# A change to a kernel

A Trainium2 kernel in raw Bass. Each change is traced through the code before it is run; then its result is given, and at the end why.

## The inputs

From the reference program:

~~~python
D_MODEL = 1024
BATCH = 1
SEQ = 256
DEPTH = 2
GRID_W = 64
CTX_LEN = 256
D_MIX = 1024
HEAD_DIM = 64
EPS = 1e-6
A_GROUPS = 4
A_WIDTH = A_GROUPS * HEAD_DIM
CHUNK = 128
B_HEADS = 8
B_KV_HEADS = 2
B_GROUP = B_HEADS // B_KV_HEADS
B_WIDTH = B_HEADS * HEAD_DIM
B_KV_WIDTH = B_KV_HEADS * HEAD_DIM
Q_BLOCK = 128
ATTN_SCALE = HEAD_DIM ** -0.5
ROPE_THETA = 10000.0
HALF_ROT = HEAD_DIM // 2
ROPE_FREQS = HALF_ROT // 2
C_HEADS = 4
C_WIDTH = C_HEADS * HEAD_DIM
M_CHUNK = 128
F_BIAS_LO = 3.0
F_BIAS_HI = 6.0
SPLIT_SIZES = (A_WIDTH, A_WIDTH, A_WIDTH,
               B_WIDTH, B_KV_WIDTH, B_KV_WIDTH, B_WIDTH,
               C_WIDTH, C_WIDTH, C_WIDTH, C_WIDTH, C_WIDTH, 4 * C_HEADS)
D_IN = 3 * A_WIDTH + 2 * B_WIDTH + 2 * B_KV_WIDTH + 5 * C_WIDTH + 4 * C_HEADS
N_MIXERS = 2
N_A_LAYERS = (DEPTH + 1) // 2
N_B_LAYERS = DEPTH // 2
ATTN_SCALE_2 = HEAD_DIM ** -0.5
A_DILATED = ((128, 1), (512, 4), (2048, 16))
A_N_GROUPS = 3
B_HEADS_2 = D_MODEL // HEAD_DIM
def setup_inputs(seed=0):
    out = dict(first_inputs(seed))
    for name, value in second_inputs(seed + 1).items():
        if name != "x":
            out[name + "_2"] = value
    return out
def setup_inputs(seed=0):
    import zlib
    import numpy as np
    out = dict(_drawn_inputs(seed))
    spreads = {}
    factors = {'b_ada': 4.506,
     'g_norm': 5.502,
     'b_s': 8.0,
     'g_q': 8.0,
     'g_k': 8.0,
     'g_head': 8.0,
     'norm_mix_2': 8.0,
     'norm_ffn_2': 4.813,
     'rel_bias_2': 4.696,
     'a_q_norm_2': 8.0,
     'a_k_norm_2': 8.0,
     'b_f_bias_2': 8.0,
     'b_q_norm_2': 8.0,
     'b_k_norm_2': 8.0,
     'router_group_b_2': 7.751,
     'router_expert_b_2': 8.0}
    for name, (base, spread) in spreads.items():
        noise = np.random.default_rng([zlib.crc32(name.encode()), seed]).standard_normal(out[name].shape)
        drawn = base * np.exp(spread * noise) if base else spread * noise
        out[name] = __import__('jax').numpy.asarray(drawn.astype(out[name].dtype))
    for name, factor in factors.items():
        out[name] = (out[name] * factor).astype(out[name].dtype)
    return out
~~~

## The kernel

This version passes the check below. Parts that the changes do not touch are left out, as marked.

~~~python
from contextlib import ExitStack
import numpy as np
import concourse.bass as bass
from concourse import mybir
F32 = mybir.dt.float32
F32R = mybir.dt.float32r
ALU = mybir.AluOpType
ACT = mybir.ActivationFunctionType
AX = mybir.AxisListType
D = 1024
KB = D // 128
T = 4
LAT = (2, 3)
HD = 64
EPS = 1e-6
NEG = -1e30
ROWS_EARLY, ROWS_LATE = 6, 21
EARLY_BEFORE, LATE_BEFORE = 10, 20
X_BLOCK1, X_MOE = 6, (10, 14)
D_IN = 3344
AU, AV, AZ, BQ, BK, BV, BZ, CQ, CK, CV, CO, CZ, CG = 0, 256, 512, 768, 1280, 1408, 1536, 2048, 2304, 2560, 2816, 3072, 3328
RING = 6
SLOT = 2048
GELU = 0.7978845608028654
N_EXP = 16
CONV = 3
FF = 256
PLACES = ((0,), (0, 1), (1,), (1,))
SMALLEST, FIRST_SMALL = 3, 3
EXPERTS = [(s, e) for e in range(4) for s in (1, 0, 2, 3)]
MOE_UNITS = [(x, t) for x, (s, _) in enumerate(EXPERTS) for t in PLACES[s]]
MOE_ITEMS = [(0, 0), (0, 1)] + [it for x in range(1, N_EXP) for it in ((x, 0), (x, 1), (x - 1, 2))] + [(N_EXP - 1, 2)]
R_HOT, R_G16, R_LOGITS = 72, 192, 256
CHUNKS = [(3072, 3344), (1024, 1536), (512, 1024), (0, 512), (2048, 2560), (2560, 3072), (1536, 2048)]
CTX_LAST = [(3328, 3344), (1280, 1536), None, None, (2304, 2560), (2560, 2816), None]
CTX_PRODUCTS = [(3216, 3344)] + CTX_LAST[1:]
VC, VCC, VC2, VG, VNM, VNF, VBS = 0, 8, 16, 24, 40, 56, 72
NVA = 80
K_ID, K_J, K_U, K_L, K_MU, K_ML, K_ONE, K_COS, K_SIN, K_W4, K_EPS, K_D1, K_D2, K_D3, K_H, K_SIDES, K_SUM = \
    0, 128, 256, 384, 512, 640, 768, 896, 1024, 1152, 1156, 1157, 1165, 1168, 1192, 1208, 1210
NK = 1230
HANKEL = 384
DILATION = ((128, 1), (512, 4), (2048, 16))
MODS_BEHIND = ({0: (('ada', 0, 4),), 1: (('ada', 0, 5), ('ada', 1, 0)), 2: (('ada', 1, 1),), 3: (('ada', 1, 2), ('ada', 1, 3)), 4: (('ada', 1, 4), ('ada', 1, 5))},
               {1: (('ada2', 0, 4),), 2: (('ada2', 0, 5),)})
MODS_AHEAD_OF_OUTPUTS = 3
FIRST_MODS = (0, 2, 1, 3)
# ... lines 48 to 54 stand in the diff
SIDE_CHUNK = (6, 5)
EVICT_BY = ((0, 512, ACT.Gelu_apprx_tanh), (512, 768, ACT.Silu), (1536, 2048, ACT.Silu), (2816, 3072, ACT.Sigmoid), (3072, 3328, ACT.Silu))
def evict_parts(lo, hi):
    cuts = sorted({lo, hi} | {x for a, b, _ in EVICT_BY for x in (a, b) if lo < x < hi})
    return [(a, b, ([f for x, y, f in EVICT_BY if x <= a and b <= y] + [ACT.Copy])[0]) for a, b in zip(cuts, cuts[1:])]
def max_steps(group):
    t0, blocks, _ = group
    return [(t, a) for t in range(2) for a in range(2)] if blocks == 4 else [(None, a) for a in range(2)]
def ring_items():
    items = []
    def chunk(kind, layer, lo, hi):
        for half in range(2):
            items.append((kind, layer, lo, hi, half))
    for half in range(2):
        for c in FIRST_MODS[2 * half:2 * half + 2]:
            chunk("ada", 0, c * 512, c * 512 + 512)
        items.append(("win", 0, *CHUNKS[0], half))
    for n in range(len(CHUNKS)):
        if n + 1 < len(CHUNKS):
            items.append(("win", 0, *CHUNKS[n + 1], 0))
        for kind, layer, c in MODS_BEHIND[0].get(n, ()):
            chunk(kind, layer, c * 512, c * 512 + 512)
        if n + 1 < len(CHUNKS):
            items.append(("win", 0, *CHUNKS[n + 1], 1))
    for c in MODS_DURING[0]:
        chunk("ada2", 0, c * 512, c * 512 + 512)
    for n in range(2):
        chunk("wout", 0, n * 512, n * 512 + 512)
    chunk("ada2", 0, MODS_AHEAD_OF_OUTPUTS * 512, MODS_AHEAD_OF_OUTPUTS * 512 + 512)
    for n, (lo, hi) in enumerate(CHUNKS):
        chunk("win", 1, lo, hi)
        for kind, layer, c in MODS_BEHIND[1].get(n, ()):
            chunk(kind, layer, c * 512, c * 512 + 512)
    for c in MODS_DURING[1]:
        chunk("ada2", 0, c * 512, c * 512 + 512)
    for n in range(2):
        chunk("wout", 1, n * 512, n * 512 + 512)
    for half in range(2):
        for g in range(3):
            for part in range(3):
                lo = g * 3072 + part * 1024 + half * 512
                chunk("awin", 0, lo, lo + 512)
                if 3 * g + part in MODS_DILATED[half]:
                    layer, c = MODS_DILATED[half][3 * g + part]
                    chunk("ada2", layer, c * 512, c * 512 + 512)
        for c in MODS_BEHIND_DILATED[half]:
            chunk("ada2", 1, c * 512, c * 512 + 512)
    for half in range(2):
        for n in range(2):
            items.append(("awout", 0, n * 512, n * 512 + 512, half))
    items.append(("moe", 0))
    items.append(("bwf", 0))
    for c in range(6):
        chunk("bwin", 0, c * 512, c * 512 + 512)
        if c in MODS_FORGET:
            layer, ch = MODS_FORGET[c]
            chunk("ada2", layer, ch * 512, ch * 512 + 512)
    for half in range(2):
        for n in range(2):
            items.append(("bwout", 0, n * 512, n * 512 + 512, half))
    items.append(("moe", 1))
    return items
def build(nc, A, out):
    es = ExitStack()
    with es:
# ... lines 120 to 180 left out
        WB = [split(f"WB_{i}", 2048, at).rearrange("p (c s n) -> p c s n", c=2, s=2)
              for i, at in enumerate((gr_at, pt_at + 4 * 1024))]
# ... lines 183 to 190 left out
        ps = es.enter_context(nc.psum_tensor("ps", [128, 4096], F32))[:, :]
        hankel = nc.dram_tensor("hankel", [2, 3, 48, HANKEL], F32).ap()
        def bank(b, lo=0, hi=512):
            return ps[:, b * 512 + lo:b * 512 + hi]
# ... lines 195 to 221 left out
        def S(name):
            if name not in sem:
                sem[name] = es.enter_context(nc.semaphore(name))
            return sem[name]
# ... lines 226 to 229 left out
        for name in ("const_in", "rows_in", "rows_late", "x_in", "oh_in", "chain_dve", "chain_act", "pe_freed", "dve_freed",
                     "vec_T", "vec_cols", "silu_e", "silu_done", "ada_sums", "ada_cols", "mods_done",
# ... lines 232 to 246 left out
            def at(self, name):
                return self.n.get(name, 0)
# ... lines 249 to 252 left out
        for n, it in enumerate(flat):
# ... lines 254 to 259 left out
        for n, it in enumerate(flat):
            per_slot[n % RING] += 2 if it[0] == "moe" and it[3] < 2 else 1
            fills.append(per_slot[n % RING])
        def dma_item(sp, n):
# ... lines 264 to 268 left out
            else:
                kind, layer, lo, hi, half = it
                w = A[{"ada": "w_ada", "ada2": "w_ada_2", "win": "w_in", "wout": "w_out", "awin": "a_w_in_2",
# ... lines 272 to 277 left out
        for n, it in enumerate(flat):
            kind = it[0]
            if kind == "ada":
# ... lines 281 to 283 left out
            if kind == "ada2":
# ... lines 285 to 327 left out
        ADA_ORDER = [(0, ch) for ch in FIRST_MODS] + [it[1:] for n in range(7) for it in MODS_BEHIND[0].get(n, ())]
        def ada_index(l, ch):
            return ADA_ORDER.index((l, ch))
# ... lines 331 to 367 left out
        def _(sp):
# ... lines 369 to 381 left out
            def late_rows():
# ... lines 383 to 391 left out
                for a, name in enumerate(("a_q_norm_2", "a_k_norm_2", "b_q_norm_2", "b_k_norm_2")):
# ... lines 393 to 397 left out
            while n < len(flat):
# ... lines 399 to 417 left out
                if part < 2:
                    d4 = slot(n).rearrange("p (k w n) -> p k w n", k=4, w=2)
                    for w, name in enumerate(("w_gate_2", "w_up_2")):
# ... lines 421 to 464 left out
        def released_block(q):
            ch, k = q // 8, q % 8
            return ("b_used", 7 * ch + k + 1) if k < 7 else ("proj", mixer_units(ch))
        def mixer_units(ch):
            first = "awin" if ch < 18 else "bwin"
            at = [m for m, it in enumerate(flat) if it[0] == first][0]
            return units_at[at] + 2 * (ch if ch < 18 else ch - 18)
# ... lines 472 to 486 left out
        ident_r, causal, both = rounded[:, 0:128], [rounded[:, 128:256], rounded[:, 256:384]], rounded[:, 384:400]
# ... lines 488 to 498 left out
        def row_steps(l):
            return [(g, t, a) for g, group in enumerate(GROUPS[l]) for t, a in max_steps(group)]
# ... lines 501 to 507 left out
        def forget_chunks():
            return [(kind, 1024 * a + 512 * h, (FQT[:, 4 * h:4 * h + 4, :], FKT[:, 4 * h:4 * h + 4, :],
                                                 FV[:, :, h, 64:1088].rearrange("p t (h n) -> p t h n", h=8)[:, :, :, 0:64])[a])
                    for a, kind in enumerate("qkv") for h in range(2)]
# ... lines 512 to 541 left out
        def act_block2(act, c, link, norm, transposed_rows, evict, from_dve, rstd_small, exponentials, row_sums, row_logs, gate_rows_out, s_):
# ... lines 543 to 563 left out
            def qkv(item_kind, chunks, first, gain, beside=None):
# ... lines 565 to 582 left out
                for n, (kind, _, dst) in enumerate(chunks):
# ... lines 584 to 625 left out
            def forget_attention():
                for p in range(8):
                    row_sums(p, 8, NM2, RS2, [(i, lo, hi, 16 * i + 2 * p + t) for i in range(2)
                                              for t, (lo, hi) in enumerate(((0, 128), (128, 384)))])
                row_logs(RS2)
                gate_rows_out(1)
                for p in range(8):
                    x = exponentials(p, 384)
                    for i in range(2):
                        for b, cols in enumerate((slice(0, 256), slice(256, 384))):
# ... lines 636 to 651 left out
            def moe(i):
# ... lines 653 to 703 left out
                for x, (s, e) in enumerate(EXPERTS):
# ... lines 705 to 708 left out
                                      ).then_inc(S("moe_exp"), 1)
                    for u, n in us[:-1]:
                        gate(u, n)
                    u, n = us[-1]
                    if x + 1 < N_EXP:
                        high(MOE_ITEMS.index((x + 1, 1)), (0,))
                    if s == SMALLEST:
                        act.wait_ge(S("moe_gu"), n)
                        s_.activation(low_products(x), bank(u)[0:64, :], ACT.Copy).then_inc(S("moe_low"), 1)
                    else:
                        gate(u, n)
                    if x + 1 < N_EXP:
                        high(MOE_ITEMS.index((x + 1, 1)), (1,))
                    if s == SMALLEST:
                        act.wait_ge(S("moe_sum"), 4 * i + e + 1)
                        gate(u, n)
                    high(MOE_ITEMS.index((x, 2)))
                    for u, n in us:
                        act.wait_ge(S("moe_T"), n)
                        s_.activation(HP[:, 0, 256 * u:256 * u + 256], bank(u, 0, 256), ACT.Copy
                                      ).then_inc(S("moe_hT"), 1)
                    if x + 2 < N_EXP:
                        high(MOE_ITEMS.index((x + 2, 0)))
                    if x == FIRST_SMALL - 3:
                        act.wait_ge(S("x_lo"), 2 * i + 2)
                        link(s_.activation(XD[:, :, 0:64], XP[:, 1, :, 192:256].bitcast(F32), ACT.Copy))
                        s_.activation(XD[:, :, 64:128], XP[:, 0, :, 192:256].bitcast(F32), ACT.Copy).then_inc(S("x_small"), 1)
            transposed_rows(LAT, lambda s: A2[:, 0, 0, :], lambda s: M2[:, 0, 0:8], dst=XR)
            act.wait_ge(S("gains"), 1)
            entrance("awin", dilated_chunks(0), 0, 3)
            for half in range(2):
                qkv("awin", dilated_chunks(half), 9 * half, 0)
                dilated_attention(half)
            gate_rows_out(1)
            moe(0)
            norm(LAT, lambda s: A2[:, 1, 0, :], lambda s: M2[:, 1, 0:8], dst=XR)
            act.wait_ge(S("pv"), c.at("units"))
            entrance("bwin", forget_chunks(), 18, 5)
            for t in range(2):
                evict(FL[:, 16 * t:16 * t + 16], lambda b: b[:, 0:16])
            def log_sigmoid():
                act.wait_ge(S("lf_abs"), 1)
                link(s_.activation(BB[:, 0:32], BB[:, 0:32], ACT.Exp, scale=-1.0))
                s_.activation(BB[:, 0:32], BB[:, 0:32], ACT.Ln, bias=ones[:, 0:1]).then_inc(S("lf_ln"), 1)
            qkv("bwin", forget_chunks(), 18, 2, log_sigmoid)
            forget_attention()
            moe(1)
        def dve_block2(dve, c, invert_rstd, link, to, tt, ts, from_act, from_pe, ada_ops, feed_forward_scale, mods, norm, row_max, split_max, columns_of, out_proj, v):
            def split_x(n, half):
                dve.wait_ge(S("y_hi"), 2 * n + half - 1)
                ks = slice(4 * half, 4 * half + 4)
                tt(YP[:, 1, ks], XR[:, ks], YP[:, 0, ks].bitcast(F32), ALU.subtract).then_inc(S("y_lo"), 1)
            def low_of(item_kind, chunks, first, n, k):
                if n == len(chunks):
                    return
                q = 8 * (first + n) + k
                w, _ = block_weights(item_kind, 0, chunks, k, n)
                b = block_slot(q)
                dve.wait_ge(S("b_hi"), q + 1)
                tt(b[:, 1], w, b[:, 0].bitcast(F32), ALU.subtract).then_inc(S("b_lo"), 1)
            def entrance(item_kind, chunks, first, x):
                for half in range(2):
                    split_x(x, half)
                    for k in (2 * half, 2 * half + 1):
                        low_of(item_kind, chunks, first, 0, k)
            def qkv(item_kind, chunks, first, mod={}, beside={}):
# ... lines 775 to 783 stand in the diff
                        for t in range(2):
                            dve.wait_ge(S("evict"), c.up("evict"))
                            ins = v.reduce_sum(hs[:, 8 * t:8 * t + 8],
                                               Ef[:, 512 * t:512 * t + 512].rearrange("p (h d) -> p h d", h=8), AX.X)
                            if t == 0:
                                link(ins)
                        to("d2a", ins)
                    elif before:
                        c.up("evict", 2)
                    if n == len(chunks):
                        assert before == "v"
                        break
                    if n > 3 and n - 3 in mod:
                        columns_of("ada2", *mod[n - 3], bank(7, 0, 8) if item_kind == "bwin" else bank(6 + c.at("ada") % 2, 0, 8))
                    if n in mod:
                        ops = ada_ops("ada2", *mod[n])
                    low(n, 4)
                    low(n, 5)
                    if before in ("q", "k"):
                        from_act()
                        link(v.reciprocal(hr[:, 0:16], hr[:, 0:16]))
                        x = PTf[:, 0:1024].rearrange("p (h d) -> p h d", h=16)
                        to("d2p", tt(x, x, bc(hr[:, 0:16], HD), ALU.mult))
                    low(n, 6)
                    low(n, 7)
                    for k in range(4):
                        low(n + 1, k)
                    if n in beside:
                        beside[n]()
                    if n in mod:
                        for _ in ops:
                            pass
                    before = chunks[n][0]
            def first_max(mx, hot, x, w):
                link(v.reduce_max(mx, x, AX.X))
                link(tt(hot, x, bc(mx, 4), ALU.is_equal))
                link(tt(hot, hot, rows(K[:, K_W4:K_W4 + 4], 2), ALU.mult))
                link(v.reduce_max(w, hot, AX.X))
                link(tt(hot, hot, bc(w, 4), ALU.is_equal))
            def shift_logits():
                for i in range(2):
                    x = R[:, 56 + 160 * i:216 + 160 * i].rearrange("p (k n) -> p k n", k=KB)
                    link(tt(x, RW[:, i], bc(M2[:, i, 24:32], 20), ALU.mult))
                    link(v.reduce_sum(C_E[i], x.rearrange("p k n -> p n k"), AX.X))
            def moe(i):
                for k in range(1, KB, 2):
                    dve.wait_ge(S("xs_T"), c.up("xs_T", 2))
                    ts(XT[:, k, 256:512], bank(k, 256, 512), A2[:, i, 1, k:k + 1], op0=ALU.mult).then_inc(S("xt_dve"), 1)
                first = index[("moe", i, 0, 0)]
                def low_rows(t):
                    dve.wait_ge(S("xs_hi"), 2 * i + t + 1)
                    tt(XSL[:, t], XSF[:, t], XSH[:, t].bitcast(F32), ALU.subtract).then_inc(S("xs_lo"), 1)
                def first_low():
                    for k in range(4):
                        cols = slice(512 * k, 512 * k + 512)
                        if k % 2:
                            dve.wait_ge(S("w_hi"), 96 * i + k // 2 + 1)
                        else:
                            dve.wait_ge(S("w0_hi"), 2 * i + k // 2 + 1)
                        tt(WP[:, 1, 1, cols], slot(first)[:, cols], WP[:, 1, 0, cols].bitcast(F32), ALU.subtract
                           ).then_inc(S("w_lo" if k % 2 else "w0_lo"), 1)
                def low(m, halves=range(2)):
                    b = WP[:, (m + 1) % CONV]
                    for h in halves:
                        cols = slice(1024 * h, 1024 * h + 1024)
# ... lines 849 to 949 left out
                if i == 0:
                    for n in range(3):
                        columns_of("ada2", 1, MODS_BEHIND_DILATED[1][n], bank(6, 256 + 8 * n, 264 + 8 * n))
                    mods("ada2", 1)
# ... lines 954 to 957 left out
                for x, (s, e) in enumerate(EXPERTS):
# ... lines 959 to 1022 left out
            def dilated_attention(half):
                chunks = MODS_BEHIND_DILATED[half]
                columns_of("ada2", *MODS_DILATED[half][6], bank(6 + c.at("ada") % 2, 0, 8))
                ops = (op for ch in chunks for op in ada_ops("ada2", 1, ch))
# ... lines 1027 to 1042 left out
                columns_of("ada2", *MODS_DILATED[half][8], bank(5, 0, 8))
                if half == 0:
                    feed_forward_scale(0)
                for u in range(12):
                    p, g = u // 3, u % 3
                    if g == 2 and p < 3:
                        dilated_shift(p + 1, 5 - p % 2)
                    if u + 4 < 12:
                        dilated_row_step(u + 4)
                    if g == 1 and p < 3:
                        maxima(p + 1)
                    next(ops, None)
                    if g == 0 and p > 0:
                        finals(4 * half + p - 1, bank(4 + (p - 1) % 2))
                    if half == 0 and u >= 8:
                        low_of("awin", dilated_chunks(1), 9, 0, u - 8)
                    c.up("pv")
                    next(ops, None)
                    if half == 1 and 1 <= u < 5:
                        pair_low(u - 1)
                    if half == 1 and u in (6, 9):
                        pair_low(2 + u // 3)
                    if half == 1 and 7 <= u < 11:
                        out_low(2 * u - 14)
                        out_low(2 * u - 13)
                finals(4 * half + 3, bank(5))
                if half == 1:
                    pair_low(6)
                    for q in range(8, 16):
                        out_low(q)
                    pair_low(7)
                for _ in ops:
                    pass
                if half == 0:
                    dve.wait_ge(S("ada_cols"), c.at("ada") + 3)
                    for n, ch in enumerate(chunks):
                        columns_of("ada2", 1, ch, bank(6, 8 * n, 8 * n + 8))
            def first_inverted(t):
                if t == 2:
                    invert_rstd([2])
            def forget_attention():
                nm = NM2.rearrange("p (i q t) -> p q i t", i=2, t=2)
                def out_high(q):
                    it, w, hi, _ = out_block("bwout", q)
                    item_ready(dve, it)
                    v.tensor_copy(hi, w).then_inc(S("wo_hi"), 1)
                for p in range(8):
                    row_step(p, 8, nm[:, p])
                    out_high(p)
                for q in range(8, 12):
                    out_high(q)
                dve.wait_ge(S("row_log"), c.up("row_log"))
                link(tt(NM2, NM2, RS2, ALU.subtract))
                split_max(NM2)
                dve.wait_ge(S("max_T"), c.up("max_T"))
                scores0 = UNITS_BLOCK1 + 24
                def shift_of(p):
                    if p >= 2:
                        dve.wait_ge(S("scores"), scores0 + p - 1)
                    at = K_D3 + 3 * p
                    tt(SHIFT2[:, p % 2].rearrange("p (c q) -> p c q", c=3), rows(bank(6, 0, 128), 3), bc(K[:, at:at + 3], 128), ALU.mult
                       ).then_inc(S("shift_rows"), 1)
                def out_of(p):
                    dve.wait_ge(S("pv"), c.at("pv"))
                    dve.wait_ge(S("o_hi"), 8 + p + 1)
                    to("o_used", tt(YP[:, 1, p], bank(4 + p % 2, 0, 256), YP[:, 0, p].bitcast(F32), ALU.subtract))
                shift_of(0)
                for p in range(8):
# ... lines 1111 to 1117 stand in the diff
                        out_of(p - 1)
                    c.up("pv")
                out_of(7)
            norm(LAT, lambda s: A2[:, 0, 0, :], lambda s: M2[:, 0, 0:8], dst=XR)
            entrance("awin", dilated_chunks(0), 0, 1)
            for half in range(2):
                qkv("awin", dilated_chunks(half), 9 * half, MODS_DILATED[half])
                dilated_attention(half)
            shift_logits()
            out_proj(LAT, lambda t: 0, first_inverted)
            moe(0)
            norm(LAT, lambda s: A2[:, 1, 0, :], lambda s: M2[:, 1, 0:8], dst=XR)
            entrance("bwin", forget_chunks(), 18, 2)
            dve.wait_ge(S("evict"), c.up("evict", 2))
            f = FL.rearrange("p (t h) -> p t h", t=2)
            link(tt(f, f, rows(FB, 2), ALU.add))
            to("lf_abs", v.scalar_tensor_tensor(BB[:, 0:32], FL, -1.0, FL, ALU.mult, ALU.max))
            def log_sigmoid():
                dve.wait_ge(S("lf_ln"), 1)
                link(v.tensor_scalar(LF, FL, 0.0, -1.0, ALU.min, ALU.mult))
                to("lf", tt(LF, LF, BB[:, 0:32], ALU.add))
            def sums_of_log_sigmoid():
                dve.wait_ge(S("cums"), 1)
                link(v.tensor_copy(CUM, bank(6, 384, 416).rearrange("p (t h) -> p t h", t=2)))
                link(v.memset(NCUM.bitcast(F32), 0.0))
                cums = bank(6, 0, 384)[0:16, :]
                link(v.tensor_copy(NCUM[0:16, :], cums))
                to("cums_sb", tt(NCUM[32:48, :], cums, NCUM[0:16, :].bitcast(F32), ALU.subtract))
            qkv("bwin", forget_chunks(), 18, MODS_FORGET, beside={0: log_sigmoid, 2: sums_of_log_sigmoid})
            forget_attention()
            out_proj(LAT, lambda t: 0, first_inverted)
            moe(1)
        def pe_block2(pe, c, mm, tp, keep_warm, ada, norm_by_tile, unit, project, from_dve, head, max_rows_transposed, row_bank, gate_rows, out_proj, gate_sets):
            gate_sets[0] = 1
            def passes(dst, x, w, start, stop_):
                for n, (a, b) in enumerate(((0, 0), (0, 1), (1, 0))):
                    ins = mm(dst, x(a), w(b), start=(start and n == 0), stop=(stop_ and n == 2))
                return ins
            def qkv(item_kind, chunks, first, x, mod={}, beside={}):
                before = None
                summed = [m + 2 for m in mod if m + 2 < len(chunks)]
                tokens = [[YP[:, :, :, 128 * t:128 * t + 128] for t in range(2)] for _ in chunks]
                if item_kind == "awin":
                    for n in range(3, 9):
                        tokens[n] = [YP[:, :, :, t:256:2] for t in range(2)]
                for n in range(len(chunks)):
                    us = [c.up("proj") - 1 for _ in range(2)]
                    pe.wait_ge(S("evict"), us[1] - 3)
                    for k in range(8):
                        q = 8 * (first + n) + k
                        if n == 0 and k % 4 == 0:
                            pe.wait_ge(S("y_lo"), 2 * x + k // 4 - 1)
                        pe.wait_ge(S("b_lo"), q + 1)
                        b = block_slot(q)
                        for t in range(2):
                            ins = passes(bank(us[t] % 4), lambda s: tokens[n][t][:, s, k],
                                         lambda s: b[:, s], k == 0, k == 7)
                            if k == 7:
                                ins.then_inc(S("proj"), 1)
                        if k < 7:
                            ins.then_inc(S("b_used"), 1)
                        if k == 2 and n in beside:
                            beside[n]()
                        if k == 5 and before in ("q", "k"):
                            pe.wait_ge(S("o_used"), c.at("o_used"))
# ... lines 1183 to 1190 left out
                        if k == 5 and n in summed:
                            ada(1, bank(7, 0, 8) if item_kind == "bwin" else None)
# ... lines 1193 to 1216 left out
            def moe(i):
# ... lines 1218 to 1242 left out
                if i == 0:
                    ada(1, bank(6, 256, 264))
# ... lines 1245 to 1255 left out
                for o, terms in ((bank(3, 0, 4), ((ones, 0), (ones, 1))), (bank(3, 4, 8), ((tri[0], 0),)),
                                 (bank(3, 8, 12), ((ones, 0), (tri[0], 1)))):
                    for n, (a, t) in enumerate(terms):
# ... lines 1259 to 1261 left out
                if i == 0:
                    for n in range(1, 3):
                        ada(1, bank(6, 256 + 8 * n, 264 + 8 * n))
# ... lines 1265 to 1404 left out
            def dilated_attention(half):
# ... lines 1406 to 1460 left out
                    o, sums = bank(4 + p % 2, 0, 256), bank(4 + p % 2, 256, 512)
                    for kb in range(2):
                        for to in (o, sums):
                            for i in range(2):
                                at = 64 * (2 * p + i)
                                weights = DV[:, kb, g, at:at + 64] if to is o else ones[:, 0:64]
                                if g == 0:
                                    lo, hi = ((0, 256), (256, 384))[kb]
                                    ins = mm(to[head(i), 128 * kb:256], weights, PB2[:, u % 2, i, lo:hi],
                                             start=(kb == 0 and to is o), stop=False)
                                else:
                                    ins = mm(even_odd(to[head(i), :])[:, kb], weights, PB2[:, u % 2, i, 128 * kb:128 * kb + 128],
                                             start=False, stop=(g == 2 and kb == 1 and to is sums))
                    ins.then_inc(S("pv"), 1)
                probs0 = c.up("probs", 12) - 12
                used0 = c.up("o_used", 4) - 4
                pe.wait_ge(S("rounded"), 2)
                def maxima_transposed(p, at):
                    pe.wait_ge(S("max_rows"), c.up("max_rows"))
                    for n, o in ((0, lambda t: bank(at, 128 * t, 128 * t + 128)[0:33, :]),
                                 (3, lambda t: even_odd(bank(at, 256, 512)[0:33, :])[:, t])):
                        for t in range(2):
                            col = 2 * n + t
                            ins = tp(o(t), DM[p % 2][:, col:col + 33])
                    ins.then_inc(S("max_T"), 1)
                for u in range(4):
                    rows_of(u)
                maxima_transposed(0, 4)
                ada(1, bank(5, 0, 8))
                for u in range(12):
                    p, g = u // 3, u % 3
                    if u >= 2:
                        pe.wait_ge(S("probs"), probs0 + u - 1)
                    if half == 1 and u == 9:
                        keep_warm(2, 2 * (u % 2))
                    if g == 0:
                        pe.wait_ge(S("shift_rows"), c.up("shift_rows"))
                    scores_of(u)
                    if g == 2 and p < 3:
                        if p > 0:
                            pe.wait_ge(S("o_used"), used0 + p)
                        maxima_transposed(p + 1, 5 - p % 2)
                    if u > 0:
                        values_of(u - 1)
                    if u + 4 < 12:
                        rows_of(u + 4)
                values_of(11)
                if half == 0:
                    for n in range(3):
                        ada(1, bank(6, 8 * n, 8 * n + 8))
            def forget_attention():
                def rows_of(p):
                    def bias(b):
                        for i in range(2):
                            hot = both[:, 2 * p + i:2 * p + i + 1].to_broadcast([128, 128])
                            mm(bank(b + i, 0, 384), hot, NCUM, start=False, stop=False)
                            for lo in (0, 256):
                                ins = mm(bank(b + i, lo, lo + 128), ident_r, causal[0], start=False, stop=(lo == 256))
                        return ins
                    row_scores(FQT, FKT, p, p, 8, bias, True)
                def scores_of(p):
                    def bias(b):
                        for i in range(2):
                            for lo in (0, 256):
                                mm(bank(b + i, lo, lo + 128), ident_r, causal[1], start=False, stop=False)
# ... lines 1526 to 1532 stand in the diff
                    if p >= 2:
                        pe.wait_ge(S("o_used"), used0 + p - 1)
                    o = bank(4 + p % 2)
                    for kb, (lo, hi) in enumerate(((0, 256), (256, 384))):
                        for i in range(2):
                            at = 128 * (2 * (p % 4) + i) + 64
                            ins = mm(o[head(i), 128 * kb:256], FV[:, kb, p // 4, at:at + 64], PB2[:, p % 2, i, lo:hi],
                                     start=(kb == 0), stop=(kb == 1))
                    ins.then_inc(S("pv"), 1)
                probs0 = c.up("probs", 8) - 8
                used0 = c.up("o_used", 8) - 8
                pe.wait_ge(S("rounded"), 5)
                for p in range(8):
                    rows_of(p)
                sums0 = c.at("row_sum") - 8
                for p in range(2):
                    pe.wait_ge(S("row_sum"), sums0 + p + 5)
                    scores_of(p)
                pe.wait_ge(S("row_sum"), sums0 + 7)
                gate_rows([M2[:, 1, 16:24]])
                pe.wait_ge(S("row_sum"), sums0 + 8)
                keep_warm(5, 7)
                keep_warm(1, 7, 384)
                max_rows_transposed(6)
                keep_warm(1, 7)
                for p in range(8):
                    if p >= 2:
                        pe.wait_ge(S("probs"), probs0 + p - 1)
                        scores_of(p)
                    pe.wait_ge(S("shift_rows"), c.up("shift_rows"))
                    shifted_scores(p, p)
                    if p > 0:
                        values_of(p - 1)
                values_of(7)
            assert c.at("o_used") == OUTPUTS_BLOCK1, c.at("o_used")
            pe.wait_ge(S("mods_done"), 3)
            norm_by_tile(LAT, before_sum=3, before_last=12, before_chunks=3)
            for half in range(2):
                qkv("awin", dilated_chunks(half), 9 * half, 1, MODS_DILATED[half])
                dilated_attention(half)
            out_part("awout", M2[:, 0, 16:24], lambda n: pe.wait_ge(S("o_lo"), n))
            moe(0)
            norm_by_tile(LAT, before_sum=6, before_last=4, before_chunks=1)
            n = index[("bwf", 0)]
            for t in LAT:
                def gates_of(b):
                    item_ready(pe, n)
                    w = slot(n)[:, 0:KB * 16].rearrange("p (k n) -> p k n", k=KB)
                    for k in range(KB):
                        ins = mm(b[:, 0:16], XR[:, k, 128 * (t - 2):128 * (t - 1)], w[:, k, :],
                                 start=(k == 0), stop=(k == KB - 1))
                        if k % 4 == 1:
                            keep_warm(1, 7, 256)
                    return ins
                unit(gates_of)
            def sums_of_log_sigmoid():
                pe.wait_ge(S("lf"), 1)
                for lo in (0, 128):
                    mm(bank(6, lo, lo + 128)[0:16, :], LF[:, 0:16], tri[0], start=True, stop=True)
                mm(bank(6, 256, 384)[0:16, :], LF[:, 0:16], ones, start=True, stop=False)
                mm(bank(6, 256, 384)[0:16, :], LF[:, 16:32], tri[0], start=False, stop=True)
                mm(bank(6, 384, 400), tri[0], LF[:, 0:16], start=True, stop=True)
                mm(bank(6, 400, 416), ones, LF[:, 0:16], start=True, stop=False)
                mm(bank(6, 400, 416), tri[0], LF[:, 16:32], start=False, stop=True).then_inc(S("cums"), 1)
            qkv("bwin", forget_chunks(), 18, 2, MODS_FORGET, beside={1: sums_of_log_sigmoid})
# ... lines 1598 to 1624 left out
        def _(pool):
# ... lines 1626 to 1651 left out
            for l in range(2):
# ... lines 1653 to 1658 left out
                if l == 0:
                    pool.wait_ge(S("ada_cols"), 3)
# ... lines 1661 to 1673 left out
        def _(act):
# ... lines 1675 to 1838 left out
            def block1(l):
# ... lines 1840 to 1875 left out
                for k, (lo, hi) in enumerate(CHUNKS):
# ... lines 1877 to 1936 left out
        def _(dve):
# ... lines 1938 to 1969 left out
            def ada_ops(kind, l, ch):
                a_ = c.up("ada_dve")
                assert kind == "ada2"
                sides = ((0, 16),)
                for half in range(2):
                    n = index[(kind, l, ch * 512, ch * 512 + 512, half)]
# ... lines 1976 to 1990 left out
            def ada_cols():
                if pending:
                    kind, l, ch, a, b = pending.pop()
                    dve.wait_ge(S("ada_cols"), a + 1)
                    src = b.rearrange("p (s j) -> p s j", s=2)
                    if kind == "ada":
                        link(tt(M1[:, l, :, 4 * ch:4 * ch + 4], src,
                                rows(VB[:, l * 24 + 4 * ch:l * 24 + 4 * ch + 4], 2), ALU.add))
                    else:
                        link(tt(M2[:, l, 4 * ch:4 * ch + 4], src[:, 0, :],
                                VD[:, l * 48 + 4 * ch:l * 48 + 4 * ch + 4], ALU.add))
            def ada_copy(l, ch):
                a = ada_index(l, ch)
                dve.wait_ge(S("ada_used"), 2 * a + 2)
                to("ada_rows_sb", v.tensor_copy(ada_copy_at(a), ada_rows_at(a)))
            def ada_sums(flushes, chunks):
                dve.wait_ge(S("ada_cols0"), flushes)
                for l, ch in chunks:
                    ins = tt(M1[:, l, :, 4 * ch:4 * ch + 4], ada_cols_at(ada_index(l, ch)).rearrange("p (s j) -> p s j", s=2),
                             rows(VB[:, l * 24 + 4 * ch:l * 24 + 4 * ch + 4], 2), ALU.add)
                to("ada_sums_done", ins)
            def mods(kind, l):
                ada_cols()
                if kind == "ada":
# ... lines 2015 to 2153 left out
            def some(pieces, n):
                for _ in range(n):
                    next(pieces, None)
# ... lines 2157 to 2168 left out
            def row_max(o, bank_, x):
# ... lines 2170 to 2172 left out
                for n, src in enumerate(parts):
# ... lines 2174 to 2183 left out
            def columns_of(kind, l, ch, b):
                pending.append((kind, l, ch, c.up("ada") - 1, b))
                ada_cols()
            def attention_block1(l, gate_exponents):
                groups, chunks, steps = GROUPS[l], MODS_DURING[l], row_steps(l)
                ops = (op for ch in chunks for op in ada_ops("ada2", 0, ch))
# ... lines 2190 to 2218 left out
                for g, (_, blocks, _) in enumerate(groups):
                    for kb in range(blocks):
                        if 8 + u < len(steps):
                            step(8 + u)
                        next(ops, None)
                        if u == 4 and len(steps) > 8:
                            columns_of("ada2", 0, chunks[0], bank(5, 0, 8))
# ... lines 2226 to 2235 left out
                        next(ops, None)
# ... lines 2237 to 2239 left out
                for _ in ops:
                    pass
                for n in range(done, len(chunks)):
                    columns_of("ada2", 0, chunks[n], bank(6 + n % 2, 0, 8))
# ... lines 2244 to 2274 left out
            def block1(l):
# ... lines 2276 to 2302 left out
                def first_layer_projected(L):
                    for k in range(len(CHUNKS)):
# ... lines 2305 to 2310 left out
                        if k == 6:
                            mods("ada", 1)
# ... lines 2313 to 2346 left out
                def second_layer_projected(L):
                    chunk_gates, heads_qk, rows_v, heads_m = gates(1), qk_norm(1), layer_norm_v(L), heads_of_mlstm()
                    sums, mod8, mod9 = sums_and_gated_values(L), ada_ops("ada2", 0, 4), ada_ops("ada2", 0, 5)
                    for k in range(len(CHUNKS)):
                        for j in range(8):
# ... lines 2352 to 2358 left out
                            if k == 2:
                                if j == 7:
                                    columns_of("ada2", 0, MODS_AHEAD_OF_OUTPUTS, bank(6, 0, 8))
# ... lines 2362 to 2369 left out
                            if k == 5:
                                some(rows_v, (2, 1, 1, 0, 0, 0, 0, 0)[j])
                                some(sums, (0, 0, 1, 0, 1, 2, 2, 1)[j])
                                if j == 7:
                                    for n in range(2):
                                        columns_of("ada2", 0, 4 + n, bank(7 - n, 0, 8))
# ... lines 2376 to 2411 left out
                if l == 1:
                    mods("ada2", 0)
# ... lines 2414 to 2457 left out
                if l == 0:
                    for kb in range(4, 8):
                        low(kb)
                    all_of(ada_ops("ada2", 0, MODS_AHEAD_OF_OUTPUTS))
# ... lines 2462 to 2545 left out
            dve_block2(dve, c, invert_rstd, link, to, tt, ts, from_act, from_pe, ada_ops, feed_forward_scale, mods, norm, row_max, split_max, columns_of, out_proj, v)
        @block.tensor
        def _(pe):
# ... lines 2549 to 2562 left out
            def ada(sides, to=None):
                a, n = c.up("ada") - 1, c.up("ada_dve")
                pe.wait_ge(S("dve_freed"), 2 * n)
                to = bank(6 + a % 2, 0, 8) if to is None else to
                for s in range(sides):
                    for j in range(4):
                        ins = mm(to[:, 4 * s + j:4 * s + j + 1], ada2_acc(n)[:, 128 * j:128 * j + 128],
                                 ones[:, 0:1], start=True, stop=True)
                ins.then_inc(S("ada_cols"), 1)
            def ada_rows(l, ch):
                a = ada_index(l, ch)
                if a >= 7:
                    pe.wait_ge(S("ada_rows_sb"), a - 2)
                for half in range(2):
                    n = index[("ada", l, 512 * ch, 512 * ch + 512, half)]
# ... lines 2578 to 2583 left out
            def ada_row_cols(chunks):
# ... lines 2585 to 2587 left out
                for l, ch in chunks:
                    a = ada_index(l, ch)
# ... lines 2590 to 2640 left out
            def project(b, t, its, lo, hi, width, kk=4, lhs=lambda kb, t: XT[:, kb, 128 * t:128 * t + 128], blocks=range(KB)):
                for half, n in enumerate(its):
# ... lines 2643 to 2711 left out
            def attention_block1(l):
                groups, chunks = GROUPS[l], MODS_DURING[l]
                units = [(g, kb) for g, (_, blocks, _) in enumerate(groups) for kb in range(blocks)]
# ... lines 2715 to 2737 left out
                def values(u):
                    g, kb = units[u]
                    _, blocks, kv = groups[g]
                    pe.wait_ge(S("probs"), probs0 + u + 1)
                    if kb == 0 and g > 0:
                        pe.wait_ge(S("o_used"), c.up("o_used"))
                    for i in range(2):
                        ins = mm(bank(4)[head(i), :], P[:, kb, BV + 64 * kv:BV + 64 * kv + 64], PB[u % 2][:, 512 * i:512 * i + 512],
                                 start=(kb == 0), stop=(kb == blocks - 1))
                    ins.then_inc(S("pv"), 1)
# ... lines 2748 to 2760 left out
                for u, (g, kb) in enumerate(units):
# ... lines 2762 to 2774 left out
                    if u == 4 and len(steps) > 8:
                        ada(1, bank(5, 0, 8))
                    if u == 6 and len(steps) > 8:
                        max_rows_transposed(5)
                    if u > 0:
                        values(u - 1)
                values(len(units) - 1)
                keep_warm(1, 0)
                pe.wait_ge(S("o_used"), c.up("o_used"))
                for n in range(1 if len(steps) > 8 else 0, len(chunks)):
                    ada(1, bank(6 + n % 2, 0, 8))
            def gate_rows(cols):
                for s, col in enumerate(cols):
# ... lines 2788 to 2906 left out
            def block1(l):
# ... lines 2908 to 2932 left out
                for k, (lo, hi) in enumerate(CHUNKS):
# ... lines 2934 to 2939 left out
                    if l == 1 and k in (1, 3, 4):
                        ada(1, bank(7 if k == 3 else 6, 0, 8))
# ... lines 2942 to 2948 left out
                z_rows = list(enumerate(q for q in range(8) if q % 4 >= 2 or l == 0))
# ... lines 2950 to 3018 left out
            pe_block2(pe, c, mm, tp, keep_warm, ada, norm_by_tile, unit, project, from_dve, head, max_rows_transposed, row_bank, gate_rows, out_proj, gate_sets)
def constants():
# ... lines 3021 to 3032 left out
        for half, at in ((0, s // 64), (1, s % 64)):
# ... lines 3034 to 3046 left out
    for i in (0, 64):
        for j in range(8):
            k[i + j, K_D1 + j] = k[i + 8 + j, K_D1 + j] = 1
        for block, t in enumerate((0, 1, 1)):
# ... lines 3051 to 3054 left out
    for g, (window, dil) in enumerate(DILATION):
# ... lines 3056 to 3078 left out
~~~

## The check

Each version is built for the chip and then run in the instruction-level simulator with its race detector on. The run must end, and the outputs must be finite and agree with the reference within bounds. A version can fail by a data race, a semaphore race, a deadlock, NaN or inf, wrong values, a read of memory that it has not written, or a refusal by the build. The simulator fills memory that was never written with NaN and refuses most reads of bytes that still belong to an earlier tile. The race detector takes semaphore waits and drains, with what follows from them, as order. Queue order serves between TensorE's matmuls and transposes, except in the row-tile case below; on another engine it does not order a compute instruction's write after an earlier compute instruction's read, whatever the distance. It also counts as data races, when nothing orders them, two engines on one PSUM bank and 32-partition quadrant, reads included; two matmuls from different row tiles of one tiling mode into one bank and quadrant; and two Pool instructions in which different Q7 cores both read or both write the same 16 partitions, the cores being counted from each operand's start partition. A wait on an engine's compute instruction covers its earlier compute instructions. Most reads of SBUF or PSUM bytes last written under another tensor's name are refused, padding included.

## Change 1, to the kernel above

~~~diff
--- before.py
+++ after.py
@@ -48,7 +48,7 @@
 MODS_DURING = ((0, 1, 2), (6, 7))
 MODS_DILATED = ({2: (0, 8), 4: (0, 9), 6: (0, 10), 8: (0, 11)}, {2: (1, 3), 4: (1, 6), 6: (1, 7), 8: (1, 8)})
 MODS_BEHIND_DILATED = ((0, 1, 2), (4, 5, 9))
-MODS_FORGET = {2: (1, 10), 5: (1, 11)}
+MODS_FORGET = {4: (1, 10), 5: (1, 11)}
 GROUPS = ([(2, 4, 0), (2, 4, 1), (0, 2, 0), (0, 2, 1)], [(2, 4, 0), (2, 4, 1)])
 UNITS_BLOCK1 = 20
 OUTPUTS_BLOCK1 = 6
@@ -775,9 +775,7 @@
                 ops = iter(())
                 def low(n, k):
                     low_of(item_kind, chunks, first, n, k)
-                    if k >= 4:
-                        next(ops, None)
-                        next(ops, None)
+                    next(ops, None)
                 before = None
                 for n in range(len(chunks) + 1):
                     if before in ("q", "k"):
@@ -1111,7 +1109,9 @@
                     if p < 7:
                         shift_of(p + 1)
                     if p == 1:
-                        columns_of("ada2", *MODS_FORGET[5], bank(7, 0, 8))
+                        dve.wait_ge(S("ada_cols"), c.at("ada") + len(MODS_FORGET))
+                        for n, ch in enumerate(MODS_FORGET.values()):
+                            columns_of("ada2", *ch, bank(7, 8 * n, 8 * n + 8))
                     if p < 4:
                         out_high(12 + p)
                     if p > 0:
@@ -1526,7 +1526,8 @@
                     unshifted_scores(FQT, FKT, p, p, bias)
                 def values_of(p):
                     if p == 0:
-                        ada(1, bank(7, 0, 8))
+                        for n in range(len(MODS_FORGET)):
+                            ada(1, bank(7, 8 * n, 8 * n + 8))
                     pe.wait_ge(S("probs"), probs0 + p + 1)
                     if p == 0:
                         pe.wait_ge(S("gate_rows_sb"), 6)
~~~

### Trace

1. The diff in order.
 - `MODS_FORGET` moves ada2 chunk (1, 10) from key 2 to key 4. This touches the ring order, `qkv` on DVE and PE, and the accumulator life of that chunk.
 - `low` in DVE `qkv` now advances `ops` once for each call instead of twice for k >= 4. This covers both "awin" and "bwin".
 - DVE `forget_attention` at p == 1 waits for `ada_cols` at `c.at("ada") + 2`, then makes two `columns_of` calls on bank 7, columns 0:8 and 8:16.
 - PE `values_of(0)` issues two `ada` calls into those columns.

2. Does each side still handle (1, 10) exactly once? On PE, `summed = [m + 2 for m in mod if m + 2 < len(chunks)]`, and `forget_chunks()` has 3 kinds times 2 = 6 entries. Keys 4 and 5 give 6 and 7, so `summed` is empty and `if k == 5 and n in summed` issues nothing. Before the change key 2 gave 4. On DVE, `if n > 3 and n - 3 in mod` is reached for n = 4 and 5, giving 1 and 2, neither a key. At n = 6 the loop breaks earlier. So neither side sums inside `qkv`, and both sum two in `forget_attention`. Counts match at two each.

3. Do the "awin" counts stay? Keys are 2, 4, 6, 8 with 9 chunks. PE sums at n = 4, 6, 8; DVE takes columns at n = 5 and 7, and keys 6 and 8 in `dilated_attention`. The diff alters none of this.

4. Op stepping. In iteration n the calls are `low(n, 4)` to `low(n, 7)`, then `low(n + 1, 0)` to `low(n + 1, 3)`: 8 calls, 8 steps. The old form took 2 steps in each of 4 calls, also 8. Any remainder goes in `for _ in ops: pass` before the iteration ends. At the last chunk `low_of` returns through `if n == len(chunks): return`, yet `next(ops, None)` in `low` still runs. The generator is therefore exhausted within its own iteration, and PE's `ada` two chunks later finds its `dve_freed` count reachable.

5. Can a half-advanced generator be split badly by other DVE work? Steps now end at odd positions too, with a `low_of` or the reciprocal chain between. `attention_block1` and `dilated_attention` already take `next(ops, None)` singly with foreign operations between, and `low_of` writes only `b[:, 1]` with its own wait on `b_hi`. The body of `ada_ops` is partly left out; the printed uses show no pair that must stay adjacent.

6. Ring, 6 slots. Printed order is now b4h0, b4h1, a0, a1, b5h0, b5h1, a'0, a'1, then bwout. `low(5, 0)` to `low(5, 3)` in iteration 4 read b5h0 while later ops may still hold a1. b5h0 sits four items after b4h0, so it replaces the item two before b4h0, b3h0, which does not depend on a0 or a1. b5h1 replaces b3h1. In iteration 5 the ops need a'0, which replaces b4h0. Its release depends at most on ACT, DVE or PE finishing chunk 4. DVE has issued all eight chunk 4 lows by then (four in iteration 3, four in iteration 4), and PE's k == 5 wait during chunk 4 concerns chunk 3, which DVE normalises in iteration 4. No circle appears. bwout's first two items replace a0 and a1, which DVE released in iteration 4. The same argument covers "awin" at n = 2: A, ada, B is the same pattern. The release table itself is left out, but it is built from `flat`.

7. Accumulators. Index counting: block 1 takes 3 + 1 + 2 + 2 = 8, the dilated halves 7 + 7 = 14, so (1, 10) is index 23 and (1, 11) is 24, as before. Both now wait until `values_of(0)`. Is there room for two unread accumulators? `dilated_attention(0)` finishes `ops` for three chunks on DVE and only then waits `ada_cols` at `c.at("ada") + 3`; PE makes its three `ada` calls after `values_of(11)`. Three outstanding are already supported there, and after half 1 too, since their sums come inside `moe(0)`. The address of `ada2_acc(23)` is left out, so whether attention buffers overlap it is not shown.

8. Semaphore values. Let A be the `ada` count on entry to `forget_attention` at p == 1. DVE waits `ada_cols` >= A + 2. `columns_of` then uses a = A and A + 1, waiting A + 1 and A + 2, both already met. PE's calls raise `ada_cols` to A + 1 and A + 2 through `ins.then_inc(S("ada_cols"), 1)`, one engine in order. Each `ada` waits `dve_freed` at twice its own `ada_dve` count, and DVE has done those ops in `qkv`.

9. Bank 7 collision: PE's second `ada` writes columns 8:12 of the bank while DVE could read 0:4. The Trainium skill's PSUM page makes any two-engine access to one bank and quadrant an error. The added wait for A + 2 precedes both reads, so DVE reads only when both writes are complete. Without it the first `columns_of` would have passed at A + 1.

10. Flags: each `ada` matmul has `start=True, stop=True` on one column. Such a start clears bits over the whole bank but leaves data (the PSUM page), and nothing accumulates across these columns. DVE reads `src[:, 0, :]`, columns 0:4 of each eight, all written by `for j in range(4)` with `sides` 1. No unwritten word is read.

11. Later use of bank 7 against the DVE reads. The reads come before `out_of(0)` in DVE's p == 1 trip, through linked `tt` operations on the engine that then increments `o_used`. PE's `values_of(2)` waits `used0 + 1`, and a wait on an instruction covers its earlier ones. Between `values_of(0)` and that point PE issues scores for p = 2 and p = 3, shifted scores and values into bank 5. The bank choice for scores is left out, but the former single `ada` into bank 7 had the same window, and the reads have moved by only one small addition.

12. Deadlock at p == 1? DVE has already issued `shift_of(2)`, which waits scores0 + 1 from p = 0. PE at p = 1 needs `shift_rows` of p = 1, issued by DVE in trip 0, then runs `values_of(0)`, whose `ada` calls precede the `probs` wait. DVE is released before anything needs `out_of(0)`.

13. Consumers. Chunk 10 fills `M2[:, 1, 40:44]`, chunk 11 fills 44:48. `gate_rows([M2[:, 1, 16:24]])` before the attention reads chunks 4 and 5. `shift_logits` reads 24:32. Nothing printed reads 40:44 before p == 1, and its partner 44:48 was already produced at this same point. Distinct operand offsets `4 * ch` keep the two writes apart.

14. Weighing. Counts, ring order, PSUM separation and values all close. The riskiest new access is DVE's read of bank 7 columns 0:8 beside PE's write of 8:16, closed by `dve.wait_ge(S("ada_cols"), c.at("ada") + len(MODS_FORGET))`. The residual doubt is the unseen address of accumulator 23 during the row phase. The forecast is a pass.

Verdict before the run: it passes the check (chance of passing: 82 in 100).

### Result

The version passed the check.

## Why change 1 passed

A near version failed with a data race:

~~~text
PsumBankConflict: PSUM bank conflict (core 0): DVE READ(ps) and the earlier PE WRITE(ps) both use PSUM bank 7, partitions 0-31, and nothing orders them: the earlier instruction is PE instruction #5503 and engine DVE is only synchronized with PE instructions through #5499.
Prior Instruction I-14297 :  PE Matmult out=[dt.float32@ps_set+3843:[[4096, 128], [1, 1]]] in=[dt.float32@K_set+768:[[1230, 128], [1, 1]], dt.float32@acc_set+384:[[2048, 128], [1, 128]]] start_tensor_calc=True stop_tensor_calc=True tile_size=(128, 128) tile_position=(0, 0)  update:S[ada_cols]++1
[cut]
~~~

From that version to this one:

~~~diff
--- before.py
+++ after.py
@@ -1110,6 +1110,7 @@
                         shift_of(p + 1)
                     if p == 1:
+                        dve.wait_ge(S("ada_cols"), c.at("ada") + len(MODS_FORGET))
                         for n, ch in enumerate(MODS_FORGET.values()):
-                            columns_of("ada2", *ch, bank(7, 256 * n, 256 * n + 8))
+                            columns_of("ada2", *ch, bank(7, 8 * n, 8 * n + 8))
                     if p < 4:
                         out_high(12 + p)
@@ -1527,5 +1528,5 @@
                     if p == 0:
                         for n in range(len(MODS_FORGET)):
-                            ada(1, bank(7, 256 * n, 256 * n + 8))
+                            ada(1, bank(7, 8 * n, 8 * n + 8))
                     pe.wait_ge(S("probs"), probs0 + p + 1)
                     if p == 0:
~~~

The easiest place to break is bank 7 in `forget_attention`. PE now sums two chunks there back to back: `ada(1, bank(7, 8 * n, 8 * n + 8))` runs for n = 0 and 1, and each call ends in one `ada_cols` increment after four matmuls. DVE's `ada_cols()` waits only for `a + 1`, so its first wait, A + 1, passes while PE may still be writing the second chunk into the same bank.

The added `dve.wait_ge(S("ada_cols"), c.at("ada") + len(MODS_FORGET))` asks for A + 2 before either read, and a wait on an instruction covers PE's earlier ones.

The near version lacked that line. Its message names PE's write at `ps_set+3843`, which is 7 * 512 + 259: column 256 + 3, the last of the second `ada`. DVE was synchronized only through #5499, four matmuls before #5503. That the DVE side was the first `columns_of` read is likely, since its instruction is not printed.

That version had the chunks 256 columns apart, and distance did not help. The check counts bank and 32-partition quadrant, and the PSUM page states the same for the chip. The move to `8 * n` is therefore not what cures it; 8-column spacing without the wait was not run, but falls under the same rule.

The trace in hindsight. The forecast was right. Step 9 decided it: it said the first `columns_of` would have passed at A + 1 without the new wait, which is the near version's fault. The recount agrees: accumulator indices 23 and 24 from 8 + 14, eight `low` calls per chunk, and `b5h0` replacing `b3h0` in a ring of six.

Step 5 leaned on the left-out body of `ada_ops`, step 6 on the left-out release table, step 7 on the left-out address of `ada2_acc`, and step 11 on left-out score banks and partly on the earlier single `ada`. The pass settles those doubts for the simulator: the single stepping, the ring order and the longer-held accumulator met no fault there. A chip run was not made.

To carry over. When a change makes PE write two results into one PSUM bank and quadrant where it wrote one, check that the reader on another engine waits for the last write before its first read, or that PE's later write waits for that read, since separate columns of a bank and quadrant give no protection.
